# A change to a kernel

A Trainium2 kernel in Tile. Each change is traced through the code before it is run; then its result is given, and at the end why.

## The inputs

From the reference program:

~~~python
D_MODEL = 1024
BATCH = 1
SEQ = 128
DEPTH = 1
DEC_BATCH = 1
DEC_SEQ = 2048
PAST_LEN = 128
GRID_W = 64
N_MIXERS = 2
HGRN_EXPAND = 128
HGRN_HEADS = D_MODEL // HGRN_EXPAND
HGRN_DK = HGRN_EXPAND
HGRN_DV = D_MODEL // HGRN_HEADS
CHUNK = 32
N_HGRN = (DEPTH + N_MIXERS - 1) // N_MIXERS
N_CONV = DEPTH // N_MIXERS
CONV_W = 3
D_FF = 2816
N_MOD = 6
EPS = 1e-6
kernel_name = "hybrid_hgrn2_shortconv_dit_step"
_drawn_inputs = setup_inputs
def setup_inputs(seed: int = 0) -> dict:
    key = jax.random.key(seed)
    ks = jax.random.split(key, 22)
    hk = HGRN_HEADS * HGRN_DK
    hv = HGRN_HEADS * HGRN_DV
    def nrm(k, shape, scale):
        return jax.random.normal(k, shape, jnp.float32) * scale
    return {
        "x_prompt": nrm(ks[0], (BATCH, SEQ, D_MODEL), 1.0),
        "x_sample": nrm(ks[1], (DEC_BATCH, DEC_SEQ, D_MODEL), 1.0),
        "state_hgrn": nrm(ks[2], (DEC_BATCH, N_HGRN, 2, HGRN_HEADS, HGRN_DK, HGRN_DV), 0.5),
        "c": nrm(ks[3], (DEC_BATCH, D_MODEL), 1.0),
        "c_ctx": nrm(ks[4], (D_MODEL,), 1.0),
        "ada_w": nrm(ks[5], (DEPTH, D_MODEL, N_MOD * D_MODEL), 0.5 * D_MODEL ** -0.5),
        "ada_b": nrm(ks[6], (DEPTH, N_MOD * D_MODEL), 0.02),
        "norm_mix_w": 1.0 + nrm(ks[7], (DEPTH, D_MODEL), 0.05),
        "norm_ffn_w": 1.0 + nrm(ks[8], (DEPTH, D_MODEL), 0.05),
        "hgrn_w_in": nrm(ks[9], (N_HGRN, D_MODEL, 3 * hk + 2 * hv), D_MODEL ** -0.5),
        "hgrn_lower_bounds": nrm(ks[10], (2, N_HGRN + 1, hk), 0.1),
        "hgrn_gnorm_w": 1.0 + nrm(ks[11], (N_HGRN, HGRN_DV), 0.05),
        "hgrn_w_out": nrm(ks[12], (N_HGRN, hv, D_MODEL), hv ** -0.5),
        "sconv_w_in": nrm(ks[13], (N_CONV, D_MODEL, 3 * D_MODEL), D_MODEL ** -0.5),
        "sconv_conv_w": nrm(ks[14], (N_CONV, CONV_W, D_MODEL), CONV_W ** -0.5),
        "sconv_conv_b": nrm(ks[15], (N_CONV, D_MODEL), 0.01),
        "sconv_w_out": nrm(ks[16], (N_CONV, D_MODEL, D_MODEL), D_MODEL ** -0.5),
        "ffn_w_up": nrm(ks[17], (DEPTH, D_MODEL, 2 * D_FF), D_MODEL ** -0.5),
        "ffn_conv_w": nrm(ks[18], (DEPTH, CONV_W, D_FF), CONV_W ** -0.5),
        "ffn_conv_b": nrm(ks[19], (DEPTH, D_FF), 0.01),
        "ffn_w_down": nrm(ks[20], (DEPTH, D_FF, D_MODEL), D_FF ** -0.5),
        "final_norm_w": 1.0 + nrm(ks[21], (D_MODEL,), 0.05),
    }
def setup_inputs(seed=0):
    import zlib
    import numpy as np
    out = dict(_drawn_inputs(seed))
    spreads = {}
    factors = {'state_hgrn': 8.0, 'norm_ffn_w': 4.145, 'hgrn_gnorm_w': 5.545, 'ffn_conv_b': 26.512}
    for name, (base, spread) in spreads.items():
        noise = np.random.default_rng([zlib.crc32(name.encode()), seed]).standard_normal(out[name].shape)
        drawn = base * np.exp(spread * noise) if base else spread * noise
        out[name] = __import__('jax').numpy.asarray(drawn.astype(out[name].dtype))
    for name, factor in factors.items():
        out[name] = (out[name] * factor).astype(out[name].dtype)
    return out
~~~

## The kernel

This version passes the check below. Parts that the changes do not touch are left out, as marked.

~~~python
from contextlib import ExitStack
import concourse.bass as bass
import concourse.tile as tile
from concourse import mybir
from concourse.masks import make_identity
from concourse._compat import with_exitstack
F32 = mybir.dt.float32
F16 = mybir.dt.float16
U32 = mybir.dt.uint32
AF = mybir.ActivationFunctionType
ALU = mybir.AluOpType
PSUM = bass.MemoryType.PSUM
DRAM = bass.MemoryType.DRAM
P = 128
D = 1024
KT = D // P
HEADS = 8
NLAT = 2048
NCTX = 128
NTOK = NLAT + NCTX
NCB = 22
ROW = 64
# ... lines 23 to 25 left out
PIECES = [(0, 512), (512, 512), (1024, 512), (1536, 512), (2048, 128)]
CTX = 4
PV_ADAB = 0
PV_NM = 48
PV_NF = 56
PV_FW = 64
# ... lines 32 to 36 left out
PV_N = 209
# ... lines 38 to 53 left out
):
    nc = tc.nc
    V = nc.vector
    A = nc.scalar
    T = nc.tensor
    G = nc.gpsimd
    sb = ctx.enter_context(tc.tile_pool(name="sb", bufs=1))
    ps = ctx.enter_context(tc.tile_pool(name="ps", bufs=4, space=PSUM))
    dr = ctx.enter_context(tc.tile_pool(name="dr", bufs=1, space=DRAM))
    uid = [0]
    def tl(shape, dt, tag, bufs=1):
        uid[0] += 1
        return sb.tile(shape, dt, tag=tag, name=f"{tag}_{uid[0]}", bufs=bufs)
    def pt(shape, tag, dt=F32):
# ... lines 68 to 84 stand in the diff
    V.tensor_copy(I16, I32)
    ones = tl([P, P], F32, "ones")
    G.memset(ones, 1.0)
    mh = tl([P, 4], F32, "mh")
    G.memset(mh, -0.5)
    m32 = tl([P, 512], F32, "m32")
    G.memset(m32, 0.0)
    G.memset(m32.rearrange("p (b c) -> p b c", c=32)[:, :, 0:1], 1.0)
    mk = tl([P, 2, 64], F32, "mk")
    G.memset(mk, 1.0)
    for hf in range(2):
        sl = slice(64 * hf, 64 * hf + 64)
        G.affine_select(out=mk[sl, 0], in_=mk[sl, 0], compare_op=ALU.is_ge, fill=0.0,
                        base=0, pattern=[[1, 64]], channel_multiplier=-1)
        G.affine_select(out=mk[sl, 1], in_=mk[sl, 1], compare_op=ALU.is_ge, fill=0.0,
                        base=0, pattern=[[-1, 64]], channel_multiplier=1)
# ... lines 101 to 103 left out
    pv = tl([P, PV_N], F32, "pv")
    nc.sync.dma_start(pv, pvec)
    cst = tl([P, 2, KT], F32, "cst")
    lbx = tl([P, 2, 2, 8], F32, "lbx")
    lbv = pv[:, PV_LB : PV_LB + 32].rearrange("p (d i h) -> p d i h", d=2, i=2)
    lbm = tl([P, 2, 8], F32, "lbm")
    V.tensor_tensor(lbm, lbv[:, :, 0], lbv[:, :, 1], ALU.max)
    for i in range(2):
        V.tensor_tensor(lbx[:, :, i], lbv[:, :, i], lbm, ALU.subtract)
    A.activation(lbx, lbx, AF.Exp)
    V.tensor_tensor(lbm, lbx[:, :, 0], lbx[:, :, 1], ALU.add)
    V.reciprocal(lbm, lbm)
# ... lines 116 to 125 stand in the diff
    cws = tl([P, 66], F32, "cws")
    V.tensor_scalar_mul(cws, pv[:, PV_CW : PV_CW + 66], IWS)
    mod = tl([P, 48, 2], F32, "mod")
    def ada_add(j0, j1, acc):
        V.tensor_tensor(
            mod[:, j0:j1], acc,
            pv[:, PV_ADAB + j0 : PV_ADAB + j1].unsqueeze(2).to_broadcast([P, j1 - j0, 2]),
            ALU.add)
    def ada_first(chunk):
        pr = [pt([2, 512], "pj") for _ in range(2)]
        for k in range(KT):
            raw = rt([P, D], F32, "wp")
            nc.sync.dma_start(raw, ada01[chunk, k])
            for i in range(2):
                T.matmul(pr[i], cst[:, :, k], raw[:, i * 512 : (i + 1) * 512],
                         start=(k == 0), stop=(k == KT - 1))
        row = rt([2, D], F32, "wr")
        for i in range(2):
            A.activation(row[:, i * 512 : (i + 1) * 512], pr[i], AF.Copy)
        pc = pt([P, KT, 2], "sc")
        for k in range(KT):
            T.transpose(pc[:, k], row[:, k * P : (k + 1) * P], I32[:2, :2])
        ada_add(8 * chunk, 8 * chunk + 8, pc)
    def ada_one(j):
        raw = rt([P, D], F32, "wr")
        nc.sync.dma_start(raw, adaT[(j - 16) * P : (j - 15) * P, :])
        for s in range(2):
            junk = rt([P, D], F16, "og")
            V.scalar_tensor_tensor(junk, raw, 1.0, cs[s], ALU.mult, ALU.mult,
                                   accum_out=mod[:, j, s : s + 1])
    wmod = tl([P, 2, 8, 2], F32, "wmod")
    def norm_scale(i, col, chunk):
# ... lines 158 to 174 stand in the diff
        pr = pt([1, 512], "pj")
        for k in range(KT):
            sq = rt([P, 512], F32, tags[k % len(tags)])
            A.activation(sq[:, :n], xs[k][:, :n], AF.Square)
            T.matmul(pr[:, :n], ones[:, 0:1], sq[:, :n], start=(k == 0), stop=(k == KT - 1))
        row = rt([1, 512], F32, "og")
        A.activation(row[:, :n], pr[:, :n], AF.Copy)
        pss = pt([P, 4], "sc")
        for j in range(nb):
            T.matmul(pss[:, j : j + 1], row[:, j * P : (j + 1) * P], ones[0:1, 0:1],
                     start=True, stop=True)
        return pss
    def sumsq(xs, n, tags, eng):
        nb = n // P
        acc = rt([P, 512], F32, tags[2])
        A.activation(acc[:, :n], xs[0][:, :n], AF.Square)
        for k in range(1, KT):
            sq = rt([P, 512], F32, tags[k % 2])
            A.activation(sq[:, :n], xs[k][:, :n], AF.Square)
            eng.tensor_tensor(acc[:, :n], acc[:, :n], sq[:, :n], ALU.add)
        pss = pt([P, 4], "sc")
        for j in range(nb):
            T.matmul(pss[:, j : j + 1], acc[:, j * P : (j + 1) * P], ones[:, 0:1],
                     start=True, stop=True)
        return pss
    def modulated(xs, bc, n, i, chunk, s, alloc, ttag):
        hs = []
# ... lines 202 to 211 left out
    def load_w(src, dsthi, dstlo, scale=WS):
# ... lines 213 to 215 left out
        if isinstance(scale, float):
            A.activation(dsthi, r3, AF.Copy, scale=scale)
        else:
            A.activation(dsthi, r3, AF.Identity, scale=scale)
        V.scalar_tensor_tensor(dstlo, r3, scale, dsthi, ALU.mult, ALU.subtract)
    def mm3(out, whl, hhl, n, first, last):
        T.matmul(out, whl[0], hhl[:, 0, :n], start=first, stop=False)
        T.matmul(out, whl[0], hhl[:, 1, :n], start=False, stop=False)
        T.matmul(out, whl[1], hhl[:, 0, :n], start=False, stop=last)
    H = {}
    XS = {}
    def load_x(p):
        t0, n = PIECES[p]
# ... lines 229 to 267 stand in the diff
        return t.rearrange("p (b h c) -> p b h c", h=2, c=64)
    def qtr(t):
        return t.rearrange("p (b h g c) -> p b h g c", h=2, g=2, c=32)
    PC = {}
    spill = {}
    WT = {}
    def head_weights(hd):
        wq = []
        for i in range(3):
            w = rt([P, 2, KT, P], F16, "wp")
            load_w(w_in[hd, i], w[:, 0], w[:, 1])
            wq.append(w)
        wvg = [rt([P, KT, 2 * P], F16, "wp") for _ in range(2)]
        for i in range(2):
# ... lines 282 to 288 stand in the diff
        small = n != 512
        wq, wvg = WT[hd]
        st = PC.setdefault((hd, p), {})
        for i in ((0, 1), (2,))[part]:
            pj = pt([P, 512], "pj")
            for k in range(KT):
                mm3(pj[:, :n], (wq[i][:, 0, k], wq[i][:, 1, k]), hp[k], n, k == 0, k == KT - 1)
# ... lines 296 to 305 stand in the diff
        sg = tl([P, n], F32, "sgc", 2) if small else rt([P, 512], F32, "sg")
        for j0 in range(0, nb, 2):
            m = min(2, nb - j0)
            pj = pt([P, 2, 2, P], "pj")
            for jj in range(m):
                tok = slice((j0 + jj) * P, (j0 + jj + 1) * P)
                o = pj[:, :, jj, :]
                for k in range(KT):
                    T.matmul(o, hp[k][:, 0, tok], wvg[0][:, k], start=(k == 0), stop=False)
                    T.matmul(o, hp[k][:, 0, tok], wvg[1][:, k], start=False, stop=False)
                    T.matmul(o, hp[k][:, 1, tok], wvg[0][:, k], start=False, stop=(k == KT - 1))
            A.activation(vt[:, j0 * P : (j0 + m) * P].rearrange("p (b c) -> p b c", c=P),
                         pj[:, 0, :m], AF.Copy, scale=IWS)
            A.activation(sg[:, j0 * P : (j0 + m) * P].rearrange("p (b c) -> p b c", c=P),
# ... lines 320 to 344 stand in the diff
        D32 = W5[:, :, :, :, last]
        rD = tl([P, 2, 2, 2, 1], F32, "rD", 2)
        Dh = tl([P, 2, 2, 1], F32, "Dh", 2)
# ... lines 348 to 375 stand in the diff
        st = PC[hd, p]
        c = slice(u * nt, (u + 1) * nt)
        if u == 0:
            if p != CTX:
                st["op"] = rt([P, 512], F32, "op")
# ... lines 381 to 411 stand in the diff
                    cc_ = slice(j * P + 64 * hf, j * P + 64 * hf + 64)
# ... lines 413 to 466 stand in the diff
        n = nb * P
# ... lines 468 to 481 stand in the diff
                                   ALU.mult, ALU.mult)
        o16 = rt([P, 2, 512], F16, "o16")
        A.activation(o16[:, 0, :n], og[:, :n], AF.Copy)
        V.tensor_tensor(o16[:, 1, :n], og[:, :n], o16[:, 0, :n], ALU.subtract)
        st["o16"] = o16
    def turn(hd, p):
        nb = PIECES[p][1] // P
        n = nb * P
        o16 = PC[hd, p]["o16"]
        pT = pt([P, 2, 512], "sc", F16)
        for i in range(2):
            for j in range(nb):
                c = slice(j * P, (j + 1) * P)
                T.transpose(pT[:, i, c], o16[:, i, c], I16)
        oT = rt([P, 2, 512], F16, "oT")
        A.activation(oT[:, :, :n], pT[:, :, :n], AF.Copy)
        sp = dr.tile([P, 2, n], F16, tag=f"sp{hd}_{p}", name=f"sp{hd}_{p}")
        nc.sync.dma_start(sp, oT[:, :, :n])
        spill[hd, p] = sp
    def back(hd, p):
        st = PC[hd, p]
        if p == CTX - 1:
            SB = rt([P, 4, P], F32, "SB")
            nc.sync.dma_start(SB[:, 3], state[1, hd])
            st["SB"] = SB
        SB, op, kvb, qb, D128 = st["SB"], st["op"], st["kvb"], st["qb"], st["D128b"]
        if p > 0:
            SBn = rt([P, 4, P], F32, "SB")
            PC[hd, p - 1]["SB"] = SBn
        for j in range(3, -1, -1):
            dst = SB[:, j - 1] if j > 0 else (SBn[:, 3] if p > 0 else None)
# ... lines 513 to 568 stand in the diff
    for i, chunk in enumerate((2, 5)):
        V.tensor_scalar_mul(g64[:, i], mod[:, 8 * chunk : 8 * chunk + 8], IWS)
    wo = []
    for m in range(KT):
        w = rt([P, 2, KT, P], F16, "wp")
        load_w(w_out[m], w[:, 0], w[:, 1], gw64)
        wo.append(w)
    X = {}
# ... lines 577 to 593 stand in the diff
        t0, n = PIECES[p]
        X[p] = []
        for m in range(KT):
            x = tl([P, 512], F32, "H", 32) if n == 512 else tl([P, n], F32, "Hc", 8)
            nc.sync.dma_start(x, xT[m * P : (m + 1) * P, t0 : t0 + n])
            X[p].append(x)
    def project(p, heads, ms=range(KT)):
        n = PIECES[p][1]
        s = int(p == CTX)
        for m in ms:
            pj = pt([P, 512], "pj")
            for k in heads:
                mm3(pj[:, :n], (wo[m][:, 0, k], wo[m][:, 1, k]), OG[p, k], n,
                    k == heads[0], k == heads[-1])
            x = X[p][m]
# ... lines 609 to 664 stand in the diff
        cbias = pv[:, PV_CB + cb : PV_CB + cb + 1]
        pa = pt([P, 512], "pj")
        pg = pt([P, 512], "pj")
        for pp, w in ((pa, wa), (pg, wg)):
            for k in range(KT):
# ... lines 670 to 676 stand in the diff
                               ALU.mult, ALU.add)
        V.scalar_tensor_tensor(y3[:, :, : row - 1], a3[:, :, 1:], w2, y3[:, :, : row - 1],
                               ALU.mult, ALU.add)
        A.activation(y[:, :n], y[:, :n], AF.Silu)
        V.scalar_tensor_tensor(y[:, :n], pg[:, :n], IWS, y[:, :n], ALU.mult, ALU.mult)
        u = rt([P, 2, 512], F16, utag)
# ... lines 683 to 688 stand in the diff
            wa = rt([P, 2, KT, P], F16, "wp")
            load_w(w_up[cb, 0], wa[:, 0], wa[:, 1])
            wg = rt([P, 2, KT, P], F16, "wp")
            load_w(w_up[cb, 1], wg[:, 0], wg[:, 1])
            ws.append((wa, wg))
        wd = []
        for cb in (c2, c2 + 1):
# ... lines 696 to 714 stand in the diff
    from concourse.bass_utils import run_bass_kernel_spmd as run
    g = {k: np.asarray(v) for k, v in inputs.items()}
    f = np.ascontiguousarray
    def cols(a):
        return a.reshape(-1, P).T
    xT = f(np.concatenate([g["x_sample"][0], g["x_prompt"][0]], axis=0).T)
    ada01 = f(g["ada_w"][0][:, : 2 * D].reshape(KT, P, 2, D).transpose(2, 0, 1, 3))
    adaT = f(g["ada_w"][0][:, 2 * D :].T)
    cc = f(np.concatenate([g["c"], g["c_ctx"][None]], axis=0))
# ... lines 724 to 733 left out
    state = f(g["state_hgrn"][0, 0])
# ... lines 735 to 738 left out
    args = {k: nc.dram_tensor(k, a.shape, mybir.dt.from_np(a.dtype), kind="ExternalInput").ap()
            for k, a in arrays.items()}
    for k, shape in outs.items():
        args[k] = nc.dram_tensor(k, shape, F32, kind="ExternalOutput").ap()
# ... lines 743 to 747 left out
~~~

## The check

Each version is built for the chip and then run in the instruction-level simulator with its race detector on. The run must end, and the outputs must be finite and agree with the reference within bounds. A version can fail by a data race, a semaphore race, a deadlock, NaN or inf, wrong values, a read of memory that it has not written, or a refusal by the build. The simulator fills memory that was never written with NaN and refuses most reads of bytes that still belong to an earlier tile. Tile gives a tile its slot at its first write; tiles of one tag take their slots in the order in which the code first writes them, while other ready work may be reordered; a deadlock over slots is found when the kernel is built.

## Change 1, to the kernel above

~~~diff
--- before.py
+++ after.py
@@ -68,17 +68,29 @@
         uid[0] += 1
         return ps.tile(shape, dt, tag=tag, name=f"{tag}_{uid[0]}", bufs=4)
     BUFS = {
-        "q": 2, "f": 4, "v": 2, "k": 1, "W": 1, "V": 1, "qh": 1, "kh": 1, "ks": 1, "kT": 1,
+        "q": 2, "f": 2, "v": 2, "k": 1, "W": 1, "V": 1, "qh": 1, "kh": 1, "kT": 1,
         "SB": 2, "og": 1, "o16": 1, "oT": 1,
         "op": 5, "qb": 4, "kvb": 4, "sg": 5,
-        "qi": 2, "qx": 1, "kx": 1, "Am": 2, "SF": 3,
+        "q3": 2, "k3": 1, "qx": 1, "Am": 2, "SF": 3,
         "wp": 8, "wr": 2,
     }
     def rt(shape, dt, tag):
         return tl(shape, dt, tag, BUFS[tag])
-    EV = ["q", "q", "f", "f", "f", "f", "v", "v"]
-    OD = ["k", "W", "V", "qh", "kh", "ks", "kT", "op"]
     LV = ["op", "qb", "kvb", "sg"]
+    def eight(group, shape, dt):
+        if group == "lv":
+            return lambda k: rt(shape, dt, LV[k % 4])
+        tags = {"even": ["q", "q", "v", "v", "f", None, "f", None],
+                "odd": ["k", "W", "V", "qh", "kh", "kT", "k3", "op"]}[group]
+        pair = []
+        def get(k):
+            if tags[k] is None:
+                return pair[-1][:, 1]
+            if tags[k] == "f":
+                pair.append(rt([P, 2] + shape[1:], dt, "f"))
+                return pair[-1][:, 0]
+            return rt(shape, dt, tags[k])
+        return get
     I32 = tl([P, P], F32, "I32")
     make_identity(nc, I32)
     I16 = tl([P, P], F16, "I16")
@@ -116,10 +128,8 @@
     V.tensor_tensor(lbm, lbm, lbx[:, :, 0], ALU.mult)
     c0 = tl([P, 2, 8], F32, "c0")
     c1 = tl([P, 2, 8], F32, "c1")
-    c1n = tl([P, 2, 8], F32, "c1n")
     V.tensor_scalar(c0, lbm, 0.5, 0.5, ALU.mult, ALU.add)
     V.tensor_scalar(c1, lbm, -0.5, 0.5, ALU.mult, ALU.add)
-    V.tensor_scalar(c1n, lbm, 0.5, -0.5, ALU.mult, ALU.add)
     A.activation(cst, pv[:, PV_C : PV_C + 16].rearrange("p (s k) -> p s k", s=2), AF.Silu)
     gw64 = tl([P, 1], F32, "gw64")
     V.tensor_scalar_mul(gw64, pv[:, PV_GN : PV_GN + 1], WS)
@@ -158,17 +168,18 @@
         V.scalar_tensor_tensor(
             wmod[:, i], mod[:, 8 * chunk : 8 * chunk + 8], 1.0,
             pv[:, col : col + 8].unsqueeze(2).to_broadcast([P, 8, 2]), ALU.add, ALU.mult)
-    def rstd_bc(pss, n):
+    def rstd_bc(pss, n, tag):
         nb = n // P
         r = tl([P, 4], F32, "rs", 2)
         V.tensor_scalar(r[:, :nb], pss[:, :nb], 1.0 / D, EPS, ALU.mult, ALU.add)
         r2 = tl([P, 4], F32, "rs2", 2)
         G.tensor_tensor(r2[:, :nb], r[:, :nb], mh[:, :nb], ALU.pow)
+        dg = rt([P, 4, P], F32, tag)
+        V.tensor_tensor(dg[:, :nb], I32.unsqueeze(1).to_broadcast([P, nb, P]),
+                        r2[:, :nb].unsqueeze(2).to_broadcast([P, nb, P]), ALU.mult)
         bc = pt([P, 512], "sc")
         for j in range(nb):
-            dg = tl([P, P], F32, "dg", 1)
-            V.tensor_scalar_mul(dg, I32, r2[:, j : j + 1])
-            T.matmul(bc[:, j * P : (j + 1) * P], ones, dg, start=True, stop=True)
+            T.matmul(bc[:, j * P : (j + 1) * P], ones, dg[:, j], start=True, stop=True)
         return bc
     def sumsq_pe(xs, n, tags):
         nb = n // P
@@ -229,39 +240,23 @@
         XS[p] = []
         if p == CTX:
             xc = rt([P, KT, n], F32, "wr")
+            get = lambda k: xc[:, k]
+        else:
+            get = eight(("even", "odd", "lv", "lv")[p], [P, 512], F32)
         for k in range(KT):
-            if p == CTX:
-                x = xc[:, k]
-            else:
-                x = rt([P, 512], F32, (EV, OD, LV + LV, LV + LV)[p][k])
+            x = get(k)
             nc.sync.dma_start(x[:, :n], xT[k * P : (k + 1) * P, t0 : t0 + n])
             XS[p].append(x)
     def norm1(p, pss):
         n = PIECES[p][1]
-        bc = rstd_bc(pss, n)
+        bc = rstd_bc(pss, n, "o16")
         def alloc(k):
             if n == 512:
                 return tl([P, 2, 512], F16, "H", 32)
             return tl([P, 2, n], F16, "Hc", 8)
         H[p] = modulated(XS[p], bc, n, 0, 0, int(p == CTX), alloc, ["SB"])
     SQ = ["o16", "oT", "og", "SB"]
-    load_x(0)
-    ps0 = sumsq_pe(XS[0], 512, SQ)
-    ada_first(1)
-    ada_first(0)
-    norm_scale(0, PV_NM, 1)
-    load_x(1)
-    norm1(0, ps0)
     SQ3 = ["o16", "oT", "og"]
-    norm1(1, sumsq(XS[1], 512, SQ3, V))
-    load_x(2)
-    load_x(CTX)
-    cs = []
-    for s in range(2):
-        t = rt([P, D], F32, "wp")
-        nc.sync.dma_start(t, cc[s : s + 1, :].partition_broadcast(P))
-        A.activation(t, t, AF.Silu)
-        cs.append(t)
     def blk(t):
         return t.rearrange("p (b h c) -> p b h c", h=2, c=32)
     def half(t):
@@ -282,7 +277,7 @@
             load_w(w_in[hd, 3 + i], wvg[0][:, :, i * P : (i + 1) * P],
                    wvg[1][:, :, i * P : (i + 1) * P])
         WT[hd] = (wq, wvg)
-    def project_in(hd, p, part):
+    def project_in(hd, p, part, mid=()):
         t0, n = PIECES[p]
         nb = n // P
         hp = H[p]
@@ -296,10 +291,15 @@
             if i == 0:
                 st["q"] = tl([P, n], F32, "qc", 1) if small else rt([P, 512], F32, "q")
                 A.activation(st["q"], pj[:, :n], AF.Silu, scale=IWS)
+                run(mid)
             else:
-                ft = tl([P, n], F32, "fc", 2) if small else rt([P, 512], F32, "f")
+                d = i - 1
+                if d == 0:
+                    st["f"] = tl([P, 2, n], F32, "fc", 1) if small else rt([P, 2, 512], F32, "f")
+                ft = st["f"][:, d]
                 A.activation(ft, pj[:, :n], AF.Tanh, scale=0.5 * IWS)
-                st["f", i - 1] = ft
+                A.activation(ft, ft, AF.Identity, bias=c0[:, d, hd : hd + 1],
+                             scale=c1[:, d, hd : hd + 1])
         if part == 0:
             return
         vt = tl([P, n], F32, "vc", 1) if small else rt([P, 512], F32, "v")
@@ -320,25 +320,20 @@
                          pj[:, 1, :m], AF.Silu, scale=IWS)
         st["v"] = vt
         st["sg"] = sg
-    def direction(hd, nb, d, qt, th, tiles):
+    def direction(nb, d, qt, f, k_, W, Vs, qh, kh, D128):
         n = nb * P
         a = d
         b = 1 - d
-        k_, W, Vs, qh, kh, ks, qi, qx, kx, D128 = tiles
-        V.tensor_scalar(k_, th, c1n[:, d, hd : hd + 1], c1[:, d, hd : hd + 1],
-                        ALU.mult, ALU.add)
-        V.tensor_scalar(th, th, c1[:, d, hd : hd + 1], c0[:, d, hd : hd + 1],
-                        ALU.mult, ALU.add)
         if d == 0:
-            V.tensor_tensor_scan(W, m32[:, :n], th, 1.0, ALU.max, ALU.mult)
+            V.tensor_tensor_scan(W, m32[:, :n], f, 1.0, ALU.max, ALU.mult)
             V.memset(Vs[:, n - 1 : n], 1.0)
-            V.tensor_tensor_scan(Vs[:, : n - 1][:, ::-1], th[:, 1:n][:, ::-1],
+            V.tensor_tensor_scan(Vs[:, : n - 1][:, ::-1], f[:, 1:n][:, ::-1],
                                  m32[:, 1:n], 1.0, ALU.mult, ALU.max)
             last = 31
         else:
-            V.tensor_tensor_scan(W[:, ::-1], m32[:, :n], th[:, ::-1], 1.0, ALU.max, ALU.mult)
+            V.tensor_tensor_scan(W[:, ::-1], m32[:, :n], f[:, ::-1], 1.0, ALU.max, ALU.mult)
             V.memset(Vs[:, 0:1], 1.0)
-            V.tensor_tensor_scan(Vs[:, 1:n], th[:, : n - 1], m32[:, 1:n], 1.0,
+            V.tensor_tensor_scan(Vs[:, 1:n], f[:, : n - 1], m32[:, 1:n], 1.0,
                                  ALU.mult, ALU.max)
             last = 0
         W5 = qtr(W)
@@ -348,28 +343,10 @@
         V.reciprocal(rD[:, :nb, :, :, 0], D32)
         V.tensor_tensor(Dh[:, :nb, :, 0], D32[:, :, :, 0], D32[:, :, :, 1], ALU.mult)
         V.tensor_tensor(D128, Dh[:, :nb, 0], Dh[:, :nb, 1], ALU.mult)
-        ha, hb = a, b
-        q5, k5, V5 = qtr(qt), qtr(k_), qtr(Vs)
-        qh5, kh5 = qtr(qh), qtr(kh)
-        qi5, ks5 = qtr(qi), qtr(ks)
-        qx4 = qx.rearrange("p b (g c) -> p b g c", g=2)
-        kx4 = kx.rearrange("p b (g c) -> p b g c", g=2)
-        def bc32(t, h, g):
-            return t[:, :nb, h, g].to_broadcast([P, nb, 32])
-        DW = W5[:, :, :, :, last : last + 1]
         V.tensor_tensor(blk(qh)[:, :, b], blk(qt)[:, :, b], blk(W)[:, :, b], ALU.mult)
         V.tensor_tensor(blk(kh)[:, :, a], blk(k_)[:, :, a], blk(Vs)[:, :, a], ALU.mult)
-        for h, dst in ((ha, qi5[:, :, ha]), (hb, qx4)):
-            V.tensor_tensor(dst[:, :, a], q5[:, :, h, a], W5[:, :, h, a], ALU.mult)
-            V.tensor_tensor(dst[:, :, b], qh5[:, :, h, b], bc32(DW, h, a), ALU.mult)
-            V.tensor_tensor(qh5[:, :, h, a], dst[:, :, a], bc32(rD, h, a), ALU.mult)
-        for h, dst in ((hb, ks5[:, :, hb]), (ha, kx4)):
-            V.tensor_tensor(dst[:, :, b], k5[:, :, h, b], V5[:, :, h, b], ALU.mult)
-            V.tensor_tensor(dst[:, :, a], kh5[:, :, h, a], bc32(DW, h, b), ALU.mult)
-            V.tensor_tensor(kh5[:, :, h, b], dst[:, :, b], bc32(rD, h, b), ALU.mult)
-        V.tensor_tensor(half(qi)[:, :, hb], qx, Dh[:, :nb, ha].to_broadcast([P, nb, 64]), ALU.mult)
-        V.tensor_tensor(half(ks)[:, :, ha], kx, Dh[:, :nb, hb].to_broadcast([P, nb, 64]), ALU.mult)
-    def unit(hd, p, u):
+        return W5, W5[:, :, :, :, last : last + 1], rD, Dh
+    def unit1(hd, p, u):
         t0, n = PIECES[p]
         nb = min(2, n // P)
         nt = nb * P
@@ -381,31 +358,59 @@
                 st["qb"] = rt([P, 512], F32, "qb")
                 st["kvb"] = rt([P, 512], F32, "kvb")
             else:
-                st["op"] = tl([P, n], F32, "opc", 2)
-                st["qb"] = rt([P, 256], F32, "qi")
+                st["op"] = tl([P, n], F32, "opc", 1)
+                st["qb"] = tl([P, n], F32, "qbc", 1)
             st["D128b"] = tl([P, 4, 1], F32, "D128b", 6)
-        if p == 0 and u == 0:
-            S0 = rt([P, 2, P], F32, "SF")
-            nc.sync.dma_start(S0[:, 0], state[0, hd])
-            st["SF"] = S0
-        vt = st["v"][:, c]
         k_ = rt([P, 2, 256], F32, "k")
         W = rt([P, 2, 256], F32, "W")
         Vs = rt([P, 2, 256], F32, "V")
         qh = rt([P, 2, 256], F32, "qh")
         kh = rt([P, 2, 256], F32, "kh")
-        ks = rt([P, 2, 256], F32, "ks")
-        qx = rt([P, 2, 2, 64], F32, "qx")
-        kx = rt([P, 2, 2, 64], F32, "kx")
-        qif = rt([P, 256], F32, "qi")
-        D128f = tl([P, 2, 1], F32, "D128f", 2)
+        q3 = rt([P, 2, 3, 64], F32, "q3")
+        k3 = rt([P, 2, 2, 3, 64], F32, "k3")
+        qx = rt([P, 2, 64], F32, "qx")
+        D128f = tl([P, 2, 1], F32, "D128f", 3)
+        st["u", u] = {"q3": q3, "D128f": D128f}
+        qt = st["q"][:, c]
+        f = st["f"][:, :, c]
+        V.tensor_scalar(k_[:, :, :nt], f, -1.0, 1.0, ALU.mult, ALU.add)
+        for d in range(2):
+            a = d
+            b = 1 - d
+            ha, hb = a, b
+            D128 = D128f[:, :nb] if d == 0 else st["D128b"][:, u * nb : (u + 1) * nb]
+            kd, Wd, Vd, qhd, khd = (t[:, d, :nt] for t in (k_, W, Vs, qh, kh))
+            W5, DW, rD, Dh = direction(nb, d, qt, f[:, d], kd, Wd, Vd, qhd, khd, D128)
+            q5, k5, V5, qh5, kh5 = qtr(qt), qtr(kd), qtr(Vd), qtr(qhd), qtr(khd)
+            kk = k3[:, d, :nb].rearrange("p b h (g c) -> p b h g c", g=2)
+            k64 = kk[:, :, 2:0:-1] if d == 0 else kk[:, :, 1::-1]
+            def bc32(t, g):
+                return t[:, :nb, :, g].to_broadcast([P, nb, 2, 32])
+            V.tensor_tensor(k64[:, :, :, b], k5[:, :, :, b], V5[:, :, :, b], ALU.mult)
+            V.tensor_tensor(k64[:, :, :, a], kh5[:, :, :, a], bc32(DW, b), ALU.mult)
+            V.tensor_tensor(kh5[:, :, :, b], k64[:, :, :, b], bc32(rD, b), ALU.mult)
+            V.tensor_tensor(k3[:, d, :nb, 2 * d], k3[:, d, :nb, 2 - 2 * d],
+                            Dh[:, :nb, hb].to_broadcast([P, nb, 64]), ALU.mult)
+            if d == 0:
+                q64 = q3[:, :nb].rearrange("p b h (g c) -> p b h g c", g=2)[:, :, 1::-1]
+                V.tensor_tensor(q64[:, :, :, a], q5[:, :, :, a], W5[:, :, :, a], ALU.mult)
+                V.tensor_tensor(q64[:, :, :, b], qh5[:, :, :, b], bc32(DW, a), ALU.mult)
+                V.tensor_tensor(qh5[:, :, :, a], q64[:, :, :, a], bc32(rD, a), ALU.mult)
+                V.tensor_tensor(q3[:, :nb, 2], q3[:, :nb, 0],
+                                Dh[:, :nb, ha].to_broadcast([P, nb, 64]), ALU.mult)
+            else:
+                qb = st["qb"][:, c]
+                qb5 = qtr(qb)
+                qx4 = qx[:, :nb].rearrange("p b (g c) -> p b g c", g=2)
+                for h, dst in ((ha, qb5[:, :, ha]), (hb, qx4)):
+                    V.tensor_tensor(dst[:, :, a], q5[:, :, h, a], W5[:, :, h, a], ALU.mult)
+                    V.tensor_tensor(dst[:, :, b], qh5[:, :, h, b],
+                                    DW[:, :, h, a].to_broadcast([P, nb, 32]), ALU.mult)
+                    V.tensor_tensor(qh5[:, :, h, a], dst[:, :, a],
+                                    rD[:, :nb, h, a].to_broadcast([P, nb, 32]), ALU.mult)
+                V.tensor_tensor(half(qb)[:, :, hb], qx[:, :nb],
+                                Dh[:, :nb, ha].to_broadcast([P, nb, 64]), ALU.mult)
         tsc = pt([P, 3, 2, 64], "sc")
-        for d in range(2):
-            qi = qif[:, :nt] if d == 0 else st["qb"][:, c]
-            D128 = D128f[:, :nb] if d == 0 else st["D128b"][:, u * nb : (u + 1) * nb]
-            direction(hd, nb, d, st["q"][:, c], st["f", d][:, c],
-                      (k_[:, d, :nt], W[:, d, :nt], Vs[:, d, :nt], qh[:, d, :nt], kh[:, d, :nt],
-                       ks[:, d, :nt], qi, qx[:, d, :nb], kx[:, d, :nb], D128))
         for d in range(2):
             for j in range(nb):
                 for hf in range(2):
@@ -413,54 +418,75 @@
                     T.matmul(tsc[64 * hf : 64 * hf + 64, d, j], kh[:, d, cc_], qh[:, d, cc_],
                              start=True, stop=True)
         for j in range(nb):
-            for d in range(2):
-                T.matmul(tsc[64 * d : 64 * d + 64, 2, j], kx[:, d, j], qx[:, d, j],
-                         start=True, stop=True)
+            T.matmul(tsc[0:64, 2, j], k3[:, 0, j, 2], q3[:, j, 0], start=True, stop=True)
+            T.matmul(tsc[64:128, 2, j], k3[:, 1, j, 0], qx[:, j], start=True, stop=True)
         pk = pt([P, 2, 256], "sc")
         for d in range(2):
             for j in range(nb):
-                cc_ = slice(j * P, (j + 1) * P)
-                T.transpose(pk[:, d, cc_], ks[:, d, cc_], I32)
+                ks = k3[:, d, j, d : d + 2].rearrange("p h c -> p (h c)")
+                T.transpose(pk[:, d, j * P : (j + 1) * P], ks, I32)
         V.copy_predicated(sel[:, :, :nb], mku.unsqueeze(2).to_broadcast([P, 2, nb, 64]),
                           tsc[:, :2, :nb])
-        Am = rt([P, 2, 2, 64], F32, "Am")
+        Am = tl([P, 1, 2, 64], F32, "Amc") if nb == 1 else rt([P, 2, 2, 64], F32, "Am")
         for hf in range(2):
             sl = slice(64 * hf, 64 * hf + 64)
             V.tensor_tensor(Am[sl, :nb, hf], sel[sl, 0, :nb], sel[sl, 1, :nb], ALU.add)
             A.activation(Am[sl, :nb, 1 - hf], tsc[sl, 2, :nb], AF.Copy)
-        kT = rt([P, 2, 256], F32, "kT")
+        kT = tl([P, 2, nt], F32, "kTc") if nb == 1 else rt([P, 2, 256], F32, "kT")
         A.activation(kT[:, :, :nt], pk[:, :, :nt], AF.Copy)
+        st["u", u].update(Am=Am, kT=kT)
+    def unit2(hd, p, u):
+        t0, n = PIECES[p]
+        nb = min(2, n // P)
+        nt = nb * P
+        st = PC[hd, p]
+        un = st["u", u]
+        c = slice(u * nt, (u + 1) * nt)
+        if p == 0 and u == 0:
+            S0 = rt([P, 2, P], F32, "SF")
+            nc.sync.dma_start(S0[:, 0], state[0, hd])
+            st["SF"] = S0
+        vt = st["v"][:, c]
         pkv = pt([P, 2, 256], "sc")
         for d in range(2):
             for j in range(nb):
                 cc_ = slice(j * P, (j + 1) * P)
-                T.matmul(pkv[:, d, cc_], kT[:, d, cc_], vt[:, cc_], start=True, stop=True)
+                T.matmul(pkv[:, d, cc_], un["kT"][:, d, cc_], vt[:, cc_], start=True, stop=True)
         if p == CTX:
             so = tl([P, 2, P], F32, "so", 1)
             A.activation(so, pkv[:, :, :P], AF.Copy)
             nc.sync.dma_start(st_out[:, hd].rearrange("d p c -> p d c"), so)
-        else:
-            A.activation(st["kvb"][:, c], pkv[:, 1], AF.Copy)
-            SF = st["SF"]
-            fin = p == CTX - 1 and u == 1
-            if not fin:
-                Sn = rt([P, 2, P], F32, "SF")
-                if u == 0:
-                    st["SF"] = Sn
-                else:
-                    PC[hd, p + 1]["SF"] = Sn
-            V.scalar_tensor_tensor(SF[:, 1], SF[:, 0], D128f[:, 0], pkv[:, 0, :P],
+            return
+        A.activation(st["kvb"][:, c], pkv[:, 1], AF.Copy)
+        SF = un["SF"] = st["SF"]
+        D128f = un["D128f"]
+        fin = p == CTX - 1 and u == 1
+        if not fin:
+            Sn = rt([P, 2, P], F32, "SF")
+            if u == 0:
+                st["SF"] = Sn
+            else:
+                PC[hd, p + 1]["SF"] = Sn
+        V.scalar_tensor_tensor(SF[:, 1], SF[:, 0], D128f[:, 0], pkv[:, 0, :P], ALU.mult, ALU.add)
+        if not fin:
+            V.scalar_tensor_tensor(Sn[:, 0], SF[:, 1], D128f[:, 1], pkv[:, 0, P:],
                                    ALU.mult, ALU.add)
-            if not fin:
-                V.scalar_tensor_tensor(Sn[:, 0], SF[:, 1], D128f[:, 1], pkv[:, 0, P:],
-                                       ALU.mult, ALU.add)
+    def unit3(hd, p, u):
+        t0, n = PIECES[p]
+        nb = min(2, n // P)
+        nt = nb * P
+        st = PC[hd, p]
+        un = st["u", u]
+        c = slice(u * nt, (u + 1) * nt)
+        vt = st["v"][:, c]
         po = pt([P, 256], "sc")
         for j in range(nb):
             cc_ = slice(j * P, (j + 1) * P)
-            T.matmul(po[:, cc_], Am[:, j].rearrange("p h c -> p (h c)"), vt[:, cc_],
+            T.matmul(po[:, cc_], un["Am"][:, j].rearrange("p h c -> p (h c)"), vt[:, cc_],
                      start=True, stop=(p == CTX))
             if p != CTX:
-                T.matmul(po[:, cc_], qif[:, cc_], SF[:, j], start=False, stop=True)
+                T.matmul(po[:, cc_], un["q3"][:, j, 1:3].rearrange("p h c -> p (h c)"), un["SF"][:, j],
+                         start=False, stop=True)
         A.activation(st["op"][:, c], po[:, :nt], AF.Copy)
     def norm_gate(hd, p):
         nb = PIECES[p][1] // P
@@ -468,14 +494,14 @@
         st = PC[hd, p]
         op, sg = st["op"], st["sg"]
         ss = tl([P, 4], F32, "ss", 2)
+        og = rt([P, 512], F32, "og")
         for j in range(nb):
-            jk = tl([P, P], F32, "jk", 1)
-            A.activation(jk, op[:, j * P : (j + 1) * P], AF.Square, accum_out=ss[:, j : j + 1])
+            c = slice(j * P, (j + 1) * P)
+            A.activation(og[:, c], op[:, c], AF.Square, accum_out=ss[:, j : j + 1])
         r = tl([P, 4], F32, "rs", 2)
         V.tensor_scalar(r[:, :nb], ss[:, :nb], 1.0 / P, EPS, ALU.mult, ALU.add)
         r2 = tl([P, 4], F32, "rs2", 2)
         G.tensor_tensor(r2[:, :nb], r[:, :nb], mh[:, :nb], ALU.pow)
-        og = rt([P, 512], F32, "og")
         for j in range(nb):
             c = slice(j * P, (j + 1) * P)
             V.scalar_tensor_tensor(og[:, c], op[:, c], r2[:, j : j + 1], sg[:, c],
@@ -513,56 +539,88 @@
             if dst is not None:
                 V.scalar_tensor_tensor(dst, SB[:, j], D128[:, j], kvb[:, j * P : (j + 1) * P],
                                        ALU.mult, ALU.add)
+    def back_out(hd, p):
+        st = PC[hd, p]
+        op, qb, SB = st["op"], st["qb"], st["SB"]
         po = pt([P, 512], "sc")
         for j in range(3, -1, -1):
             c = slice(j * P, (j + 1) * P)
             T.matmul(po[:, c], qb[:, c], SB[:, j], start=True, stop=True)
         V.tensor_tensor(op, po, op, ALU.add)
         norm_gate(hd, p)
-    def steps(hd):
-        pv_ = hd - 1
-        U = lambda h, p, u: (lambda: unit(h, p, u))
-        B = lambda h, p: (lambda: back(h, p))
-        N = lambda h, p: (lambda: norm_gate(h, p))
-        TU = lambda h, p: (lambda: turn(h, p))
-        out = {
-            (0, 0): [U(pv_, 3, 0)],
-            (0, 1): [U(pv_, 3, 1), U(pv_, CTX, 0)],
-            (1, 0): [B(pv_, 3), U(hd, 0, 0)],
-            (1, 1): [TU(pv_, 3), B(pv_, 2), U(hd, 0, 1)],
-            (2, 0): [TU(pv_, 2), B(pv_, 1), U(hd, 1, 0)],
-            (2, 1): [TU(pv_, 1), B(pv_, 0), U(hd, 1, 1)],
-            (3, 0): [TU(pv_, 0), N(pv_, CTX), U(hd, 2, 0)],
-            (3, 1): [TU(pv_, CTX), U(hd, 2, 1)],
-        }
-        if hd == 0:
-            for key in ((0, 0), (0, 1)):
-                out[key] = []
-            for key in ((1, 0), (1, 1), (2, 0), (2, 1), (3, 0), (3, 1)):
-                out[key] = out[key][-1:]
-        return out
+    def scan_steps(hd):
+        u1 = lambda p, u: (unit1, hd, p, u)
+        u2 = lambda p, u: (unit2, hd, p, u)
+        u3 = lambda p, u: (unit3, hd, p, u)
+        bk = lambda p: (back, hd, p)
+        bo = lambda p: (back_out, hd, p)
+        tu = lambda p: (turn, hd, p)
+        return [
+            ([], []),
+            ([], []),
+            ([], [u1(0, 0)]),
+            ([u2(0, 0)], [u1(0, 1)]),
+            ([u3(0, 0), u2(0, 1)], [u1(1, 0)]),
+            ([u3(0, 1), u2(1, 0)], [u1(1, 1)]),
+            ([u3(1, 0), u2(1, 1)], [u1(2, 0)]),
+            ([u3(1, 1), u2(2, 0)], [u1(2, 1)]),
+            ([u3(2, 0), u2(2, 1)], [u1(3, 0)]),
+            ([u3(2, 1), u2(3, 0)], [u1(3, 1)]),
+            ([u3(3, 0), u2(3, 1), bk(3)], [bo(3)], [u1(CTX, 0)]),
+            ([u3(3, 1), u2(CTX, 0), bk(2)], []),
+            ([u3(CTX, 0), tu(3), bo(2), bk(1)], []),
+            ([tu(2), bo(1), bk(0)], []),
+            ([tu(1), bo(0)], []),
+            ([tu(0)], [(norm_gate, hd, CTX)]),
+            ([tu(CTX)], []),
+        ]
+    NSEG = 8
+    before, mid, after = {}, {}, {}
+    for hd in range(HEADS):
+        for i, (x, *y, z) in enumerate(scan_steps(hd)):
+            before.setdefault(hd * NSEG + i, []).extend(x)
+            mid.setdefault(hd * NSEG + i, []).extend(y[0] if y else [])
+            after.setdefault(hd * NSEG + i, []).extend(z)
+    def run(items):
+        for f, *args in items:
+            f(*args)
     nada = [16]
+    load_x(0)
+    ps0 = sumsq_pe(XS[0], 512, SQ3 + ["SB"])
+    ada_first(1)
+    ada_first(0)
+    norm_scale(0, PV_NM, 1)
+    load_x(1)
+    norm1(0, ps0)
     head_weights(0)
+    norm1(1, sumsq(XS[1], 512, SQ3, V))
+    load_x(2)
+    load_x(CTX)
+    cs = []
+    for s in range(2):
+        t = rt([P, D], F32, "wp")
+        nc.sync.dma_start(t, cc[s : s + 1, :].partition_broadcast(P))
+        A.activation(t, t, AF.Silu)
+        cs.append(t)
     for hd in range(HEADS):
-        after = steps(hd)
         for p in range(CTX):
             if hd == 0 and p > 0:
                 norm1(p + 1, sumsq(XS[p + 1], PIECES[p + 1][1], SQ3, V))
                 if p == 1:
                     load_x(3)
             for part in range(2):
-                project_in(hd, p, part)
-                if (p, part) == (3, 0) and hd + 1 < HEADS:
-                    pass
-                for f in after[p, part]:
-                    f()
+                i = hd * NSEG + 2 * p + part
+                run(before[i])
+                project_in(hd, p, part, mid.get(i, []))
+                if (p, part) == (3, 1):
+                    project_in(hd, CTX, 0)
+                    project_in(hd, CTX, 1)
+                    if hd + 1 < HEADS:
+                        head_weights(hd + 1)
+                run(after[i])
                 if hd > 0 and nada[0] < 48:
                     ada_one(nada[0])
                     nada[0] += 1
-        project_in(hd, CTX, 0)
-        project_in(hd, CTX, 1)
-        if hd + 1 < HEADS:
-            head_weights(hd + 1)
     ada_add(16, 48, mod[:, 16:48])
     norm_scale(1, PV_NF, 4)
     g64 = tl([P, 2, 8, 2], F32, "g64")
@@ -577,17 +635,19 @@
     H2 = {}
     OG = {}
     hc = []
-    def load_og(p, heads, tags):
+    def load_og(p, heads, group):
         n = PIECES[p][1]
+        if p == CTX:
+            ogc = rt([P, HEADS, 2, n], F16, "wr")
+            get = lambda k: ogc[:, k]
+        elif group is None:
+            get = lambda k: tl([P, 2, 512], F16, "H", 32)
+        elif len(heads) == 1:
+            get = lambda k: rt([P, 2, 512], F16, group)
+        else:
+            get = eight(group, [P, 2, 512], F16)
         for k in heads:
-            if p == CTX:
-                if k == 0:
-                    OG[p, -1] = rt([P, HEADS, 2, n], F16, "wr")
-                t = OG[p, -1][:, k]
-            elif tags is None:
-                t = tl([P, 2, 512], F16, "H", 32)
-            else:
-                t = rt([P, 2, 512], F16, tags[k])
+            t = get(k)
             nc.sync.dma_start(t, spill[k, p])
             OG[p, k] = t
     def load_res(p):
@@ -609,56 +669,54 @@
             V.scalar_tensor_tensor(x, pj[:, :n], g64[:, 0, m, s : s + 1], x, ALU.mult, ALU.add)
     EARLY = list(range(HEADS - 1))
     LATE = [HEADS - 1]
-    hd = HEADS - 1
-    tail = [
-        lambda: unit(hd, 3, 0),
-        lambda: (unit(hd, 3, 1), unit(hd, CTX, 0)),
-        lambda: back(hd, 3),
-        lambda: (turn(hd, 3), back(hd, 2)),
-        lambda: (turn(hd, 2), back(hd, 1)),
-        lambda: (turn(hd, 1), back(hd, 0)),
-        lambda: (turn(hd, 0), norm_gate(hd, CTX)),
-        lambda: turn(hd, CTX),
-    ]
+    step = HEADS * NSEG
     for p in (0, 1):
         load_og(p, EARLY, None)
         load_res(p)
         for i in range(4):
-            project(p, EARLY, (2 * i, 2 * i + 1))
-            tail[4 * p + i]()
+            run(before.get(step, []))
+            project(p, EARLY, (2 * i,))
+            run(mid.get(step, []))
+            project(p, EARLY, (2 * i + 1,))
+            run(after.get(step, []))
+            step += 1
+    run(before.get(step, []))
     def norm2(p):
         n = PIECES[p][1]
         s = int(p == CTX)
-        bc = rstd_bc(sumsq(X[p], n, ["og", "o16", "oT"], G), n)
-        def alloc(k):
-            if p < 2:
-                return rt([P, 2, 512], F16, LV[k % 4])
-            if p < CTX:
-                return rt([P, 2, 512], F16, (EV if p == 2 else OD)[k])
-            if k % 2 == 0:
-                hc.append(rt([P, 2, 2, n], F16, "qi" if k < 4 else "Am"))
-            return hc[-1][:, k % 2]
+        bc = rstd_bc(sumsq(X[p], n, SQ3, V), n, "o16")
+        if p < CTX:
+            alloc = eight(("lv", "lv", "even", "odd")[p], [P, 2, 512], F16)
+        else:
+            hs = [rt([P, 2, 2, n], F16, t) for t in ("q3", "q3", "Am", "Am")]
+            alloc = lambda k: hs[k // 2][:, k % 2]
         H2[p] = modulated(X[p], bc, n, 1, 3, s, alloc, ["SB"])
-    for p in range(len(PIECES)):
-        if p < 2:
-            load_og(p, LATE, EV if p == 0 else OD)
-            project(p, LATE)
-        else:
-            load_og(p, EARLY + LATE, EV if p == 2 else OD)
-            load_res(p)
-            project(p, EARLY + LATE)
-        norm2(p)
-    def final_norm(p):
-        t0, n = PIECES[p]
-        bc = rstd_bc(sumsq(X[p], n, ["op", "qb", "kvb"], G), n)
+    for p in (0, 1):
+        load_og(p, LATE, ("q", "k")[p])
+        project(p, LATE)
+    load_og(2, EARLY + LATE, "even")
+    load_res(2)
+    project(2, EARLY + LATE)
+    norm2(0)
+    load_og(3, EARLY + LATE, "odd")
+    load_res(3)
+    project(3, EARLY + LATE)
+    norm2(1)
+    load_og(CTX, EARLY + LATE, None)
+    load_res(CTX)
+    project(CTX, EARLY + LATE)
+    norm2(2)
+    def final_norm(p, c, n):
+        t0 = PIECES[p][0] + c
+        xs = [x[:, c : c + n] for x in X[p]]
+        bc = rstd_bc(sumsq(xs, n, ["op", "qb", "kvb"], V), n, "qb")
         for m in range(KT):
             y = rt([P, 512], F32, LV[m % 4])
-            V.scalar_tensor_tensor(y[:, :n], X[p][m], pv[:, PV_FW + m : PV_FW + m + 1],
+            V.scalar_tensor_tensor(y[:, :n], xs[m], pv[:, PV_FW + m : PV_FW + m + 1],
                                    bc[:, :n], ALU.mult, ALU.mult)
             nc.sync.dma_start(yT[m * P : (m + 1) * P, t0 : t0 + n], y[:, :n])
-    def up(cb, p, wa, wg, utag):
-        n = PIECES[p][1]
-        hp = H2[p]
+    def up(cb, p, c, n, wa, wg, utag):
+        hp = [h[:, :, c : c + n] for h in H2[p]]
         w0 = cws[:, cb : cb + 1]
         w1 = cws[:, 22 + cb : 23 + cb]
         w2 = cws[:, 44 + cb : 45 + cb]
@@ -670,7 +728,7 @@
                 mm3(pp[:, :n], (w[:, 0, k], w[:, 1, k]), hp[k], n, k == 0, k == KT - 1)
         y = rt([P, 512], F32, "SB")
         A.activation(y[:, :n], pa[:, :n], AF.Identity, bias=cbias, scale=w1)
-        row = ROW if n == 512 else n
+        row = ROW if p != CTX else n
         y3 = y[:, :n].rearrange("p (r c) -> p r c", c=row)
         a3 = pa[:, :n].rearrange("p (r c) -> p r c", c=row)
         V.scalar_tensor_tensor(y3[:, :, 1:], a3[:, :, : row - 1], w0, y3[:, :, 1:],
@@ -683,6 +741,16 @@
         A.activation(u[:, 0, :n], y[:, :n], AF.Copy)
         V.tensor_tensor(u[:, 1, :n], y[:, :n], u[:, 0, :n], ALU.subtract)
         return u
+    def down(wd, us, p, c, n):
+        s = int(p == CTX)
+        for m in range(KT):
+            pd = pt([P, 512], "sc")
+            for i in range(2):
+                mm3(pd[:, :n], (wd[i][:, 0, m], wd[i][:, 1, m]), us[i], n, i == 0, i == 1)
+            x = X[p][m][:, c : c + n]
+            V.scalar_tensor_tensor(x, pd[:, :n], g64[:, 1, m, s : s + 1], x, ALU.mult, ALU.add)
+    late = []
+    num = 0
     for c2 in range(0, NCB, 2):
         ws = []
         for cb in (c2, c2 + 1):
@@ -696,19 +764,25 @@
             w = rt([P, 2, KT, P], F16, "wp")
             load_w(w_down[cb], w[:, 0], w[:, 1])
             wd.append(w)
-        for p, (t0, n) in enumerate(PIECES):
-            s = int(p == CTX)
-            us = [up(c2 + i, p, ws[i][0], ws[i][1], (("o16", "oT"), ("og", "sg"))[i][p % 2])
-                  for i in range(2)]
-            for m in range(KT):
-                pd = pt([P, 512], "sc")
-                for i in range(2):
-                    mm3(pd[:, :n], (wd[i][:, 0, m], wd[i][:, 1, m]), us[i], n, i == 0, i == 1)
-                x = X[p][m]
-                V.scalar_tensor_tensor(x, pd[:, :n], g64[:, 1, m, s : s + 1], x,
-                                       ALU.mult, ALU.add)
+        if c2 < NCB - 2:
+            order = [(p, 0, n) for p, (t0, n) in enumerate(PIECES)]
+        else:
+            order = [(0, 0, 512), (1, 0, 512), (2, 0, 512), (CTX, 0, NCTX), (3, 0, 256),
+                     (3, 256, 256)]
+        for p, c, n in order:
+            us = [up(c2, p, c, n, ws[0][0], ws[0][1], ("o16", "oT")[num % 2])]
+            for f in late:
+                f()
+            late = []
+            us.append(up(c2 + 1, p, c, n, ws[1][0], ws[1][1], ("og", "sg")[num % 2]))
+            num += 1
+            if c2 == 0 and p < 2:
+                norm2(p + 3)
+            late.append(lambda wd=wd, us=us, p=p, c=c, n=n: down(wd, us, p, c, n))
             if c2 == NCB - 2:
-                final_norm(p)
+                late.append(lambda p=p, c=c, n=n: final_norm(p, c, n))
+    for f in late:
+        f()
 def kernel(**inputs):
     import numpy as np
     import concourse.bacc as bacc
~~~

### Trace

1. The hunks, in the diff's order.
 - BUFS: `f` goes from 4 to 2 slots; `ks`, `kx` and `qi` go; `q3` (2) and `k3` (1) come; `eight` hands out slots by group.
 - `c1n` is removed.
 - `rstd_bc` takes a tag and builds one `dg` of [P, 4, P].
 - `load_x` uses `eight`; the start-up block moves down and `cs` now comes after `head_weights(0)`.
 - `project_in` runs `mid`, pairs `f` and applies c0/c1 on ScalarE.
 - `unit` becomes `unit1`, `unit2`, `unit3` with layouts `q3`, `k3`, `qx`; CTX gets `qbc`, `Amc`, `kTc`.
 - `norm_gate` uses `og` for its squares.
 - `back` is split into `back` and `back_out`; `scan_steps` gives a 17-step schedule, 8 steps per head.
 - `load_og`, the tail and `norm2` are reordered; `norm2(3)` and `norm2(4)` move into the FFN loop.
 - FFN: `up` takes columns, `down` is deferred through `late`, and the last pair splits piece 3.

2. Gate algebra. `c0` = 0.5 + 0.5·lb and `c1` = 0.5 − 0.5·lb, so f = c0 + c1·th. The old k was c1 − c1·th, and 1 − f = 1 − c0 − c1·th is the same, since 1 − c0 = c1. `V.tensor_scalar(k_[:, :, :nt], f, -1.0, 1.0, ...)` matches.

3. Does `k3` hold the old `ks` and `kx`? For d=0, `kk[:, :, 2:0:-1]` sends half 0 to slot 2 and half 1 to slot 1. Slot 0 is slot 2 times Dh[1]. `ks` is slots 0:2 = (scaled half 0, half 1), and `kx` is slot 2, as in `k3[:, 0, j, 2]`. For d=1, half 0 goes to slot 1 and half 1 to slot 0; slot 2 is slot 0 times Dh[0]; `ks` is slots 1:3 and `kx` is slot 0. Both agree with the removed lines.

4. `q3`: half 0 goes to slot 1, half 1 to slot 0, and slot 2 = slot 0 · Dh[0]. The query for the state is `[:, j, 1:3]`, and the cross query is slot 0. For d=1, `qb5[:, :, 1]` and `qx4` repeat the old loop. The new operands have at most three free dimensions (b, h, c) in SBUF on VectorE.

5. Space. Removed: `ks` 2048, `qi` 2048, half of `qx` 512, `kx` 1024, `jk` 512, `dg` 512, one `opc` 512, plus `c1n`. Added: `q3` 3072, `k3` 3072, `qbc` 512, `Amc` 512, `kTc` 1024, plus a third `D128f` slot. `fc` and `f` keep their bytes. Growth is about 1 KiB, and the full total cannot be formed from the printed lines.

6. Start-up slots. Piece 0 takes q, q, v, v, f, f. Piece 1 takes eight odd tags, one of them `op`. Pieces 2 and 3 take two of each LV tag, so `op` reaches 5 of 5 and `qb` 4 of 4. `wp` holds 5 head tiles plus 2 `cs` = 7 of 8. These fit.

7. Schedule, slots at global step 10 (head 1, p=1, part 0). Are three `q3` tiles live: (3,1), CTX and head 1's (0,0)? CTX reads `q3` only inside `unit1`, because `unit3` guards it with `if p != CTX`. Two stay live, so it fits. `kT` and `Am` for CTX have their own tags. `SB`: `bo(3)` comes before `bk(2)`, `bo(2)` before `bk(1)`, so two slots suffice.

8. Does every `back_out` find its `op` complete? Step 10 is `([u3(3, 0), u2(3, 1), bk(3)], [bo(3)], [u1(CTX, 0)])`, while `u3(3, 1)` opens step 11. The middle list runs inside `project_in` at i == 0, thus before step 11. `back_out` does `V.tensor_tensor(op, po, op, ALU.add)` over 512 columns, but only `u3(3, 0)` has written, through `A.activation(st["op"][:, c], ...)`, columns 0 to 255. Columns 256 to 511 of this tile are unwritten and the `op` slots were used earlier by x tiles. The simulator would refuse this read. For comparison `bo(2)` in step 12 follows `u3(2,1)` in step 9, which is sound. This is a certain fault at run time, if the build ends.

9. Tail slots. Pieces 0 and 1 take 7 + 8 `H` tiles each, 30 of 32. `norm2(0)` and `norm2(1)` take 4 of each LV tag; `load_og(3)` adds one `op`, at most 5. Head 7's spill for piece 0 is written by step 71 and for CTX by `before[72]`, both before the LATE and CTX loads. This closes.

10. FFN loop, first trip: c2=0, p=0, num=0. `up(c2, ...)` returns u in tag `o16`, and the second `up` returns u in tag `og`. Each tag has one slot. `late` is empty, so no `down` has been written in the code. Then `if c2 == 0 and p < 2: norm2(p + 3)` runs `norm2(3)`, and only afterwards is `down` for piece 0 appended. It is called in the next trip, after that trip's first `up`.

11. What does `norm2(3)` need? `sumsq(X[p], n, SQ3, V)` begins with `acc = rt([P, 512], F32, tags[2])`, tag `og`. Its one slot belongs to `us[1]` of piece 0 until the matmuls of `down(0)` have read it. The first `sq` with k % 2 == 0 and the later `dg` likewise want `o16`, held by `us[0]`.

12. Could the scheduler move `down(0)` ahead and free `og`? `down` writes `pd = pt([P, 512], "sc")`. In code order, `norm2(3)` takes `pss = pt([P, 4], "sc")` and `bc` of `sc` before any `pd`. Tiles of one tag are first written in code order, so `pd` cannot be first written before `pss`. The first write of `pss` is a matmul that reads `acc`. The four `sc` slots do not help, for the order binds and not the count.

13. The cycle is closed: `acc` waits for the `og` slot; that waits for `down(0)` to read `us[1]`; `down(0)` must write `pd` in `sc` after `pss`; `pss` waits for `acc`. No timing enters. `norm2(4)` at p=1 has the same shape: `us[0]` of piece 1 sits in `oT`, which `sumsq` wants for its k = 1 square, and `down(1)` again comes later.

14. Remaining places. The last pair's order covers piece 3 as 256 + 256 columns, whole rows of 64, so the convolution edges hold. `final_norm` follows `down` of the same columns in `late`. No further fault is seen.

15. Ranking. Two certain faults stand. The read of half-written `op` (step 8) would appear only in the simulator. The slot cycle over `og` and `sc` (steps 10 to 13) is met when the kernel is built, before any instruction is simulated. The forecast is a deadlock over slots at the build, with the early `bo(3)` read behind it.

Verdict before the run: it deadlocks (chance of passing: 3 in 100).

### Result

The version deadlocked.

~~~text
DeadlockException: Deadlock detected!
Tile oT_2938_17540 (needed by I-17541, InstActivation from kernel.py::204) is waiting for a slot of tag 'oT' of pool 'sb' (bufs=1); all of that tag's slots are held by oT_2936_17534.
Tile wp_3057_18418 (needed by I-18421, InstActivation from kernel.py::228) is waiting for a slot of tag 'wp' of pool 'sb' (bufs=8); all of that tag's slots are held by wp_2915_17384, wp_2917_17389, wp_2919_17394, wp_2921_17399, wp_2923_17404, wp_2925_17409, wp_3053_18408, wp_3055_18413.
Tile wr_3062_18429 (needed by I-18430, InstDMACopy from kernel.py::225) is waiting for a slot of tag 'wr' of pool 'sb' (bufs=2); all of that tag's slots are held by wr_3058_18419, wr_3060_18424.
Tile o16_2937_17537 (needed by I-17538, InstActivation from kernel.py::204) is waiting for a slot of tag 'o16' of pool 'sb' (bufs=1); all of that tag's slots are held by o16_2930_17470.
Tile og_2935_17532 (needed by I-17533, InstActivation from kernel.py::201) is waiting for a slot of tag 'og' of pool 'sb' (bufs=1); all of that tag's slots are held by og_2934_17529.
Tile pj_3005_17862 (needed by I-17864, InstMatmult from kernel.py::233) is waiting for a slot of tag 'pj' of pool 'ps' (bufs=4); all of that tag's slots are held by pj_2964_17611, pj_2965_17612, pj_2976_17734, pj_2977_17735.
If the tiles on a line above must be live at the same time, raise bufs= for their tag or give some of them another tag.
  line 817, in kernel: with tile.TileContext(nc) as tc:
~~~

## Trying a fix

Steps 10 to 13 found it: `og_2935`, the sum of `norm2(3)`, waits on `us[1]` in `og_2934`, and `o16_2937` on `us[0]` in `o16_2930`. The repair here calls `down` before each `norm2(p + 3)`; step 8's early `bo(3)` needs `u3(3, 1)` first.

~~~diff
--- before.py
+++ after.py
@@ -567,6 +567,6 @@
             ([u3(2, 0), u2(2, 1)], [u1(3, 0)]),
             ([u3(2, 1), u2(3, 0)], [u1(3, 1)]),
-            ([u3(3, 0), u2(3, 1), bk(3)], [bo(3)], [u1(CTX, 0)]),
-            ([u3(3, 1), u2(CTX, 0), bk(2)], []),
+            ([u3(3, 0), u2(3, 1), bk(3)], [u3(3, 1), bo(3)], [u1(CTX, 0)]),
+            ([u2(CTX, 0), bk(2)], []),
             ([u3(CTX, 0), tu(3), bo(2), bk(1)], []),
             ([tu(2), bo(1), bk(0)], []),
@@ -777,7 +777,10 @@
             us.append(up(c2 + 1, p, c, n, ws[1][0], ws[1][1], ("og", "sg")[num % 2]))
             num += 1
+            late.append(lambda wd=wd, us=us, p=p, c=c, n=n: down(wd, us, p, c, n))
             if c2 == 0 and p < 2:
+                for f in late:
+                    f()
+                late = []
                 norm2(p + 3)
-            late.append(lambda wd=wd, us=us, p=p, c=c, n=n: down(wd, us, p, c, n))
             if c2 == NCB - 2:
                 late.append(lambda p=p, c=c, n=n: final_norm(p, c, n))
~~~

Both `us` tiles are read by `down` before `norm2` asks for `og`, `o16` and `oT`, and `pd` precedes `pss` in `sc`, so the cycle opens at p = 0 and p = 1. `bo(3)` now reads a full `op` and still frees one of four `qb` slots before the next head's `u1(0, 0)`. No tile is added. The growth of about 1 KiB and faults met only in simulation remain the risk, a moderate one. Chance of passing: 80 in 100.

The patched version passed the check.

The run confirms that the build now orders every instruction and that the check passes; it was not run on a chip. The patch cures the slot cycle. It gives up the deferral of `down` for pieces 0 and 1 in the first pair of the FFN loop. Calling `norm2(3)` and `norm2(4)` before that loop is another place, not tried. The `u3(3, 1)` hunk was not run alone, so its need rests on the code.

## Why change 1 failed

Tile keeps the first writes of one tag's tiles in code order, by its stated behaviour, so free `sc` slots cannot let a later `down` pass an earlier `norm2`.

Before the change, every `norm2` stood ahead of the FFN loop, and each trip's `down` matmuls directly followed its two `up` calls. For `back_out` the rule is that both halves of `op` are written first; the old `steps` placed both units of piece 3 before `back(hd, 3)`.

On a chip. The build stops while the instructions are being ordered, so no program exists and nothing reaches a chip.

The trace in hindsight. The forecast was right, by the real cause. Steps 10 to 13 decided it, and they hold. The result settles that the slot cycle over `og` and `o16` stops the build. The message has no line for `sc`: that link of the cycle rests on the order of first writes in the code, and the pass of the patched version agrees with it. The same shape for `norm2(4)` over `oT` is not named separately by the message. Step 8's second fault was never simulated in the failing version, since the build stopped first; the patched version does not have it. Step 5 formed no total, and the pass of the patched version shows that the space suffices.

To carry over. When a consumer such as `down` is deferred past newly inserted work, list the tags whose slots its inputs still hold, single-slot tags above all. The order deadlocks when the inserted work must wait for one of those slots before its own first write in a shared tag, such as `sc`, that stands ahead of the consumer's first write there.
